# A change to a kernel

A Trainium2 kernel in Tile for eight cores. Each change is traced through the code before it is run; then its result is given, and at the end why.

## The inputs

From the reference program:

~~~python
D_MODEL = 1024
BATCH = 1
SEQ = 1024
DEPTH = 1
HEAD_DIM = 64
N_HEADS_MIX = 8
BRANCH_WIDTH = N_HEADS_MIX * HEAD_DIM
N_BRANCHES = 3
IDX_HEADS = 16
IDX_DIM = 64
TOPK_MAX = 256
Q_BLOCK = 128
D_FF = 4 * D_MODEL
LN_EPS = 1e-5
DEEPNORM_ALPHA = (2.0 * DEPTH) ** 0.25
DEEPNORM_BETA = (8.0 * DEPTH) ** -0.25
FORGET_BIAS_MEAN = 3.0
IN_SIZES = (
    BRANCH_WIDTH, BRANCH_WIDTH, BRANCH_WIDTH,
    IDX_HEADS * IDX_DIM, IDX_DIM, IDX_HEADS,
    BRANCH_WIDTH, BRANCH_WIDTH, BRANCH_WIDTH,
    N_HEADS_MIX,
    BRANCH_WIDTH, BRANCH_WIDTH, BRANCH_WIDTH,
    N_BRANCHES * D_MODEL,
)
V_SECTIONS = (2, 8, 12)
IN_COLS = sum(IN_SIZES)
kernel_name = 'hybrid_dsa_fox_stickbreak_gated_deepnorm'
_drawn_inputs = setup_float32
def setup_float32(seed: int = 0) -> dict:
    key = jax.random.key(0)
    ks = jax.random.split(key, 12)
    x = jax.random.normal(ks[0], (BATCH, SEQ, D_MODEL), jnp.float32)
    sec_keys = jax.random.split(ks[1], len(IN_SIZES))
    secs = []
    for i, size in enumerate(IN_SIZES):
        sc = D_MODEL ** -0.5 * (DEEPNORM_BETA if i in V_SECTIONS else 1.0)
        secs.append(jax.random.normal(sec_keys[i], (DEPTH, D_MODEL, size), jnp.float32) * sc)
    w_in = jnp.concatenate(secs, axis=-1)
    b_forget = FORGET_BIAS_MEAN + 0.5 * jax.random.normal(ks[2], (DEPTH, N_HEADS_MIX), jnp.float32)
    w_branch = jax.random.normal(ks[3], (DEPTH, N_BRANCHES, BRANCH_WIDTH, D_MODEL), jnp.float32) * (BRANCH_WIDTH ** -0.5 * DEEPNORM_BETA)
    w_out = jax.random.normal(ks[4], (DEPTH, D_MODEL, D_MODEL), jnp.float32) * (D_MODEL ** -0.5 * DEEPNORM_BETA)
    ln1_g = 1.0 + 0.05 * jax.random.normal(ks[5], (DEPTH, D_MODEL), jnp.float32)
    ln1_b = 0.02 * jax.random.normal(ks[6], (DEPTH, D_MODEL), jnp.float32)
    w_ff1 = jax.random.normal(ks[7], (DEPTH, D_MODEL, D_FF), jnp.float32) * (D_MODEL ** -0.5 * DEEPNORM_BETA)
    w_ff2 = jax.random.normal(ks[8], (DEPTH, D_FF, D_MODEL), jnp.float32) * (D_FF ** -0.5 * DEEPNORM_BETA)
    ln2_g = 1.0 + 0.05 * jax.random.normal(ks[9], (DEPTH, D_MODEL), jnp.float32)
    ln2_b = 0.02 * jax.random.normal(ks[10], (DEPTH, D_MODEL), jnp.float32)
    return {'x': x, 'w_in': w_in, 'b_forget': b_forget, 'w_branch': w_branch, 'w_out': w_out,
            'ln1_g': ln1_g, 'ln1_b': ln1_b, 'w_ff1': w_ff1, 'w_ff2': w_ff2,
            'ln2_g': ln2_g, 'ln2_b': ln2_b}
def setup_float32(seed=0):
    import zlib
    import numpy as np
    out = dict(_drawn_inputs(seed))
    spreads = {}
    factors = {'b_forget': 64.0, 'ln1_b': 2.736, 'ln2_b': 2.924}
    for name, (base, spread) in spreads.items():
        noise = np.random.default_rng([zlib.crc32(name.encode()), seed]).standard_normal(out[name].shape)
        drawn = base * np.exp(spread * noise) if base else spread * noise
        out[name] = __import__('jax').numpy.asarray(drawn.astype(out[name].dtype))
    for name, factor in factors.items():
        out[name] = (out[name] * factor).astype(out[name].dtype)
    return out
def setup_inputs():
    return {k: jnp.asarray(v).astype(jnp.bfloat16) for k, v in setup_float32(0).items()}
~~~

## The kernel

This version passes the check below. Parts that the changes do not touch are left out, as marked.

~~~python
import concourse.bass as bass
from concourse import mybir
from concourse.replica_groups import get_cc_xor_peer_info
BF = mybir.dt.bfloat16
F32 = mybir.dt.float32
ACT = mybir.ActivationFunctionType
ALU = mybir.AluOpType
AX = mybir.AxisListType
ET = mybir.EngineType
NEG = -1.0e30
ALPHA = 2.0 ** 0.25
EPS = 1e-5
N_BIS = 13
GROUPS = [list(range(8))]
def input_shard_spec():
    return {}
def kernel(tc, ins, outs):
    nc = tc.nc
    out = outs[0]
    x = ins["x"][0]
    w_in = ins["w_in"][0]
    w_branch = ins["w_branch"][0]
    pid = nc.partition_id()
    SYNC = mybir.DependencyInfo(mybir.DependencyClass.Sync, mybir.DependencyReason.DATA)
    dsp = bass.ds
    def wait_for(later, earlier):
        tc.add_manual_dep(later.ins, earlier.ins.name, SYNC, reason="prefetch order")
    from contextlib import ExitStack
    with ExitStack() as ctx:
        sb = ctx.enter_context(tc.sbuf_pool(name="sb", bufs=1))
        ps = ctx.enter_context(tc.psum_pool(name="ps", bufs=1))
        nc.scalar.preload_act_table_set("softplus")
        ctx.enter_context(tc.manual_schedule(engines={ET.PE, ET.DVE, ET.Activation}))
        def T(name, shape, dt=BF, tag=None, bufs=1):
            return sb.tile(list(shape), dt, name=name, tag=tag or name, bufs=bufs)
        def big(name):
            return ps.tile([128, 1024], F32, name=name, tag="pbig", bufs=1)
        def sm(name, shape=(128, 512), dt=F32):
            return ps.tile(list(shape), dt, name=name, tag="psm", bufs=6)
        def kslice(w, lo, n):
            return w[:, lo : lo + n].rearrange("(t p) c -> p t c", p=128)
        def headcols(base, n=64):
            return w_in[:, dsp(pid * n + base, n)].rearrange("(t p) c -> p t c", p=128)
        def exchange(dst, src, stream, gather=False):
            with tc.collective(replica_groups=GROUPS, shared_outs=[dst], sems=1, stream=stream) as cc:
                (recv,) = cc.sems
                if gather:
                    inc = cc.remote_dma_broadcast_einops(dst, src, remote_sem=recv, repeat="R p f -> S p R f")
                else:
                    inc = cc.remote_dma_broadcast_einops(dst, src, remote_sem=recv, rearrange="R p S f -> S p R f")
                cc.wait_inc(recv, inc, acquire=[dst])
        def mm(out_, lhsT, rhs, start, stop):
            return nc.tensor.matmul(out_, lhsT=lhsT, rhs=rhs, start=start, stop=stop, skip_group_check=True)
        wsm = T("wsm", [128, 8, 1112], tag="S3")
        WKI, WQK, WV, WG = 0, 128, 512, 728
# ... lines 56 to 69 left out
        xloads.append(nc.sync.dma_start(out=xown[:], in_=x[dsp(pid * 128, 128), :]))
# ... lines 71 to 78 left out
        xloads.append(nc.sync.dma_start(out=bfb[:], in_=ins["b_forget"][0].partition_broadcast(128)))
        def select(t_, op, fill, base, pattern, mult):
            nc.gpsimd.affine_select(out=t_, in_=t_, compare_op=op, fill=fill, base=base, pattern=pattern,
                                    channel_multiplier=mult)
# ... lines 83 to 94 left out
        def warm(k):
            wu = sm("wu")
            for _ in range(k):
                nc.tensor.matmul(wu[:], lhsT=wz[:, 0:128], rhs=wz[:], start=True, stop=True)
        warm(9)
        xT = T("xT", [128, 8, 8, 128], tag="S2")
        def x_T(t):
            pt = sm("pt", (128, 1024), BF)
            for d in range(8):
                nc.tensor.transpose(pt[:, d * 128 : d * 128 + 128], xs[:, t, d * 128 : d * 128 + 128], ident)
            ptv = pt[:].rearrange("p (d s) -> p d s", d=8)
            nc.vector.tensor_copy(out=xT[:, t, 0:5], in_=ptv[:, 0:5])
            nc.scalar.copy(out=xT[:, t, 5:8], in_=ptv[:, 5:8])
        qis = T("qis", [128, 8, 128], tag="C3")
        qiT = T("qiT", [128, 8, 128], tag="A2")
        def qi_quarter(n):
            pq = sm("pqi", (128, 256))
            for d in range(8):
                mm(pq[:], wqi[:, d], xT[:, 2 * n : 2 * n + 2, d], d == 0, d == 7)
            nc.scalar.copy(out=qis[:, 2 * n : 2 * n + 2].rearrange("p a b -> p (a b)"), in_=pq[:])
        kio = T("kio", [128, 128], tag="kio")
        kiT = T("kiT", [128, 8, 128], tag="KIT")
# ... lines 117 to 130 left out
        exchange(qiT[:], qis[:], "idx")
        pk = sm("pki", (128, 128))
        for d in range(8):
            nc.tensor.matmul(pk[:], lhsT=wsm[:, d, WKI : WKI + 128], rhs=xoT[:, d], start=d == 0, stop=d == 7)
        nc.vector.tensor_copy(out=kio[:], in_=pk[:])
        exchange(kiT[:], kio[:], "ki", gather=True)
        pw = sm("pw", (128, 16))
        for d in range(8):
            nc.tensor.matmul(pw[:], lhsT=xoT[:, d], rhs=wsm[:, d, WV + 200 : WV + 216], start=d == 0, stop=d == 7)
# ... lines 140 to 142 left out
        for h in range(16):
            (nc.vector if h < 6 else nc.gpsimd).tensor_scalar(out=dg[:, h], in0=ident, scalar1=wi[:, h : h + 1],
                                                              scalar2=None, op0=ALU.mult)
        powt = T("powt", [128, N_BIS + 1], F32)
        for j in range(N_BIS + 1):
            nc.gpsimd.memset(powt[:, j : j + 1], 2.0 ** -(j + 1))
        def aug(name):
            t_ = T(name, [128, 1024])
            nc.gpsimd.memset(t_[64:128], 0.0)
            return t_
        QF, KF, QA, KA, QS, KS = [aug(n) for n in ("QF", "KF", "QA", "KA", "QS", "KS")]
        nc.gpsimd.memset(QF[64:80], 1.0)
# ... lines 155 to 157 left out
        nc.gpsimd.memset(vall[:, 0, :, 64:65], 1.0)
        vf, vs = [vall[:, j] for j in range(2)]
        fw = T("fw", [128, 8, 8], F32)
        VAall = T("VAall", [128, 8, 512], tag="S4")
        def v_proj(t2):
            pv = sm("pv", (128, 400))
            for i in range(2):
                t = 2 * t2 + i
                for d in range(8):
                    ticks.append(mm(pv[:, 200 * i : 200 * i + 200], xT[:, t, d],
                                    wsm[:, d, WV : WV + 200], d == 0, d == 7))
            pvv = pv[:].rearrange("p (i c) -> p i c", i=2)
            ts = slice(2 * t2, 2 * t2 + 2)
            nc.scalar.copy(out=fw[:, ts], in_=pvv[:, :, 192:200])
            nc.scalar.copy(out=va[:, ts], in_=pvv[:, :, 0:64])
            for b_ in range(2):
                nc.scalar.copy(out=vall[:, b_, ts, 0:64], in_=pvv[:, :, 64 + 64 * b_ : 128 + 64 * b_])
        ticks = []
        st = T("st", [128, 16], F32)
        psc = [sm("psc%d" % n) for n in range(2)]
        pairs = [(n, hp) for n in range(2) for hp in range(8)]
        rls = {}
        extrema = []
        def dots(i):
            n, hp = pairs[i]
            rl = T("rl", [128, 2, 512], tag="rl", bufs=4)
            rls[i] = rl
            two = i % 3 != 2
            p = None if two else big("pd")
            pds = [sm("pd%d" % o) for o in range(2)] if two else [p[:, 0:512], p[:, 512:1024]]
            for o in range(2):
                ticks.append(mm(pds[o][:] if two else pds[o], qiT[64 * o : 64 * o + 64, hp],
                                kiT[64 * o : 64 * o + 64, 4 * n : 4 * n + 4].rearrange("p a b -> p (a b)"), True, True))
            if two:
                nc.vector.tensor_scalar(out=rl[:, 0], in0=pds[0][:], scalar1=0.0, scalar2=None, op0=ALU.max)
                if extrema:
                    extrema.pop(0)()
                nc.scalar.activation(out=rl[:, 1], in_=pds[1][:], func=ACT.Relu)
            else:
                nc.scalar.activation(out=rl[:].rearrange("p a b -> p (a b)"), in_=p[:], func=ACT.Relu)
        def acc(i):
            n, hp = pairs[i]
            for o in range(2):
                h = 2 * hp + o
                nc.tensor.matmul(psc[n][:], lhsT=dg[:, h], rhs=rls[i][:, o], start=h == 0, stop=h == 15)
            if hp == 7:
                for col, op in ((12 + n, ALU.min), (2 + n, ALU.max)):
                    extrema.append(lambda col=col, op=op: nc.vector.tensor_reduce(
                        out=st[:, col : col + 1], in_=psc[n][:], axis=AX.X, op=op))
        v_proj(0)
        for i in range(3):
            dots(i)
            if i == 0:
                dots0 = ticks[-1]
                for ld in xloads:
                    wait_for(ld, dots0)
# ... lines 214 to 221 left out
        class _Later:
            def __getattr__(self, nm):
                def call(*a_, **k_):
                    i = getattr(nc.gpsimd, nm)(*a_, **k_)
                    wait_for(i, dots0)
                    return i
                return call
        gp = _Later()
        def gsel(t_, op, fill_, base, pattern, mult):
            gp.affine_select(out=t_, in_=t_, compare_op=op, fill=fill_, base=base, pattern=pattern,
                             channel_multiplier=mult)
        ngD = T("ngD", [128, 128])
# ... lines 234 to 278 left out
        aI = T("aI", [128, 2, 128])
        gp.tensor_scalar(out=aI[:, 0], in0=ident, scalar1=1.1875, scalar2=None, op0=ALU.mult)
        gp.tensor_scalar(out=aI[:, 1], in0=ident, scalar1=ALPHA - 1.1875, scalar2=None, op0=ALU.mult)
        mhalf = T("mhalf", [128, 1], F32)
        gp.memset(mhalf[:], -0.5)
# ... lines 284 to 286 left out
        def headqk(j, qt, kt_):
            for n in range(2):
                ns = slice(n * 512, n * 512 + 512)
                p = sm("pqk")
                for d in range(8):
                    ticks.append(mm(p[:], wsm[:, d, WQK + 128 * j : WQK + 128 * j + 128], xT[:, 4 * n : 4 * n + 4, d], d == 0, d == 7))
                nc.scalar.activation(out=qt[0:64, ns], in_=p[0:64], func=ACT.Copy, scale=0.125)
                nc.scalar.copy(out=kt_[0:64, ns], in_=p[64:128])
        headqk(1, QF, KF)
        QAo = T("QAo", [128, 8, 128], tag="B2")
# ... lines 297 to 309 left out
        headqk(2, QS, KS)
        pc = sm("pc", (128, 8))
        nc.tensor.matmul(pc[:], lhsT=utri[:], rhs=sp[:], start=True, stop=False)
        nc.tensor.matmul(pc[:], lhsT=onesf[:], rhs=pre[:], start=False, stop=True)
        negc = T("negc", [128, 8], F32)
        nc.scalar.copy(out=negc[:], in_=pc[:])
        def rows_split(src, eng, nm):
            hb = T("hb" + nm, [128, 8])
            h16 = T("h16" + nm, [128, 16], F32)
            eng.tensor_copy(out=hb[:], in_=src)
            eng.tensor_copy(out=h16[:, 0:8], in_=hb[:])
            eng.tensor_tensor(out=h16[:, 8:16], in0=src, in1=hb[:], op=ALU.subtract)
            return h16
        def rows_T(h16):
            pT = sm("pT", (16, 128))
            nc.tensor.transpose(pT[:], h16[:], identf[:])
            return pT
        def rows_put(pT, dst, p0):
            rw = T("rw%d" % p0, [128, 128])
            nc.scalar.copy(out=rw[p0 : p0 + 16], in_=pT[:])
            nc.gpsimd.tensor_tensor(out=dst[p0 : p0 + 16].rearrange("p (a b) -> p a b", a=8),
                                    in0=rw[p0 : p0 + 16].unsqueeze(1).to_broadcast([16, 8, 128]),
                                    in1=blk2[p0 : p0 + 16].unsqueeze(2).to_broadcast([16, 8, 128]), op=ALU.mult)
        h16c = rows_split(negc[:], nc.gpsimd, "c")
        lps = T("lps", [128, 12, 512], tag="S8")
        def stick_z(pz, c, kt, q0, last):
            diag = kt >= 4 * c
            mm(pz[:, q0:512], KS[:, kt * 128 : kt * 128 + 128], QS[:, 512 * c + q0 : 512 * c + 512], True,
               last and not diag)
            if diag:
                mm(pz[:, q0 : q0 + 128], ident, ngTs[:], False, last)
        for c in range(2):
            for kt in reversed(range(4 * c + 4)):
                q0 = max(0, kt - 4 * c) * 128
                pz = sm("pzs")
                stick_z(pz, c, kt, q0, True)
                nc.scalar.activation(out=lps[:, 4 * c + kt, q0:512], in_=pz[:, q0:512], func=ACT.Softplus)
        sc = T("sc", [128, 1024], F32, tag="F4")
        junk = T("junk", [128, 1024], tag="rl", bufs=4)
        cnt = T("cnt", [128, N_BIS], F32)
        cl = T("cl", [128, N_BIS], F32)
# ... lines 351 to 357 left out
        V = nc.vector
# ... lines 359 to 363 left out
        V.tensor_tensor(out=st[:, 1:2], in0=st[:, 3:4], in1=st[:, 0:1], op=ALU.subtract)
        V.tensor_scalar(out=steps[:], in0=powt[:], scalar1=st[:, 1:2], scalar2=None, op0=ALU.mult)
        V.tensor_copy(out=mid[:, 0:1], in_=steps[:, 0:1])
        V.tensor_scalar(out=junk[:], in0=sc[:], scalar1=mid[:, 0:1], scalar2=None, op0=ALU.is_ge, op1=ALU.add,
                        accum_out=cnt[:, 0:1])
        nc.gpsimd.tensor_tensor(out=base[:, 0:1], in0=mid[:, 0:1], in1=steps[:, 1:2], op=ALU.subtract)
# ... lines 370 to 372 left out
            if j < N_BIS - 1:
                V.scalar_tensor_tensor(out=junk[:], in0=sc[:], scalar=dlt[:, j : j + 1],
                                       in1=base[:, j : j + 1].to_broadcast([128, 1024]), op0=ALU.subtract,
                                       op1=ALU.is_ge, accum_out=cnt[:, j + 1 : j + 2])
                nc.gpsimd.tensor_tensor(out=mid[:, j + 1 : j + 2], in0=base[:, j : j + 1], in1=dlt[:, j : j + 1], op=ALU.add)
                nc.gpsimd.tensor_tensor(out=base[:, j + 1 : j + 2], in0=mid[:, j + 1 : j + 2],
                                        in1=steps[:, j + 2 : j + 3], op=ALU.subtract)
            else:
                V.tensor_tensor(out=mid[:, j + 1 : j + 2], in0=base[:, j : j + 1], in1=dlt[:, j : j + 1], op=ALU.add)
        lastm, lasts = mid[:, N_BIS : N_BIS + 1], steps[:, N_BIS : N_BIS + 1]
        V.tensor_tensor(out=st[:, 6:7], in0=lastm, in1=lasts, op=ALU.add)
        vv = T("vv", [128, 1024], F32, tag="H4")
        V.scalar_tensor_tensor(out=cl[:], in0=cnt[:], scalar=255.5, in1=cnt[:], op0=ALU.is_lt, op1=ALU.mult)
        V.scalar_tensor_tensor(out=vv[:], in0=sc[:], scalar=st[:, 6:7], in1=sc[:], op0=ALU.is_lt, op1=ALU.mult)
        V.tensor_tensor(out=st[:, 5:6], in0=lastm, in1=lasts, op=ALU.subtract)
        V.tensor_reduce(out=st[:, 7:8], in_=cl[:], axis=AX.X, op=ALU.max)
        V.max(out=v8[:], in_=vv[:])
        V.tensor_scalar(out=st[:, 8:9], in0=st[:, 7:8], scalar1=-1.0, scalar2=256.0, op0=ALU.mult, op1=ALU.add)
        V.tensor_scalar(out=st[:, 9:10], in0=st[:, 8:9], scalar1=8.0, scalar2=None, op0=ALU.min)
        V.scalar_tensor_tensor(out=oh[:], in0=io8[:], scalar=st[:, 9:10], in1=v8[:], op0=ALU.is_equal, op1=ALU.mult,
                               accum_out=st[:, 10:11])
        V.tensor_tensor(out=st[:, 11:12], in0=st[:, 10:11], in1=st[:, 5:6], op=ALU.max)
        V.tensor_scalar(out=nmo[:], in0=sc[:], scalar1=st[:, 11:12], scalar2=NEG, op0=ALU.is_lt, op1=ALU.mult)
        OFS = T("OFS", [128, 8, 128], tag="C3")
        gs = T("gs", [128, 8, 384], tag="W8")
        gt = T("gt", [128, 8, 384])
        sstate = {}
        def stick_a(c, kt):
            def go():
                nk = 4 * c + 4
                if kt == nk - 1:
                    sstate[c] = [sm("pos", (128, 256)), None, None]
                po, ls, lq0 = sstate[c]
                q0 = max(0, kt - 4 * c) * 128
                lp = lps[:, 4 * c + kt]
                pz = sm("pzs2")
                stick_z(pz, c, kt, q0, False)
                mm(pz[:, q0:512], ntri[:], lp[:, q0:512], False, ls is None)
                if ls is not None:
                    mm(pz[:, lq0:512], nones[:], ls[:, lq0:512], False, True)
                as_ = T("as_", [128, 512], tag="pf", bufs=4)
                sstate[c, kt] = (as_, q0)
                nc.scalar.activation(out=as_[:, q0:512], in_=pz[:, q0:512], func=ACT.Exp)
                if kt:
                    if ls is None:
                        nls = lp
                    else:
                        nls = T("nls", [128, 512], tag="nls%d" % c, bufs=2)
                        if q0 < lq0:
                            nc.gpsimd.tensor_copy(out=nls[:, q0:lq0], in_=lp[:, q0:lq0])
                        nc.gpsimd.tensor_tensor(out=nls[:, lq0:512], in0=ls[:, lq0:512], in1=lp[:, lq0:512], op=ALU.add)
                    sstate[c] = [po, nls, q0]
            return go
        def stick_b(c, kt):
            def go():
                po = sstate[c][0]
                as_, q0 = sstate[c, kt]
                for j in range(q0 // 128, 4):
                    ticks.append(mm(po[:, 64 * j : 64 * j + 64], as_[:, j * 128 : j * 128 + 128], vs[:, kt, 0:64],
                                    kt == 4 * c + 3, kt == 0 and j == 3))
                if kt == 0:
                    nc.scalar.copy(out=OFS[:, 4 * c : 4 * c + 4, 64:128], in_=po[:].rearrange("p (j d) -> p j d", j=4))
            return go
        fstate = {}
        def fox_a(c, kt):
            def go():
                if kt == 0:
                    fstate[c] = sm("pof", (128, 260))
                q0 = max(0, kt - 4 * c) * 128
                pz = sm("pzf")
                diag = kt >= 4 * c
                mm(pz[:, q0:512], KF[:, kt * 128 : kt * 128 + 128], QF[:, 512 * c + q0 : 512 * c + 512], True, not diag)
                if diag:
                    mm(pz[:, q0 : q0 + 128], ident, ngT[:], False, True)
                pf = T("pf", [128, 512], tag="pf", bufs=4)
                fstate[c, kt] = (pf, q0)
                nc.scalar.activation(out=pf[:, q0:512], in_=pz[:, q0:512], func=ACT.Exp)
            return go
        def fox_b(c, kt):
            def go():
                po = fstate[c]
                pf, q0 = fstate[c, kt]
                nk = 4 * c + 4
                pov = po[:].rearrange("p (j d) -> p j d", j=4)
                for j in range(q0 // 128, 4):
                    ticks.append(mm(pov[:, j], pf[:, j * 128 : j * 128 + 128], vf[:, kt], kt == 0 and j == 0,
                                    kt == nk - 1))
                if kt == nk - 1:
                    rc = T("rc", [128, 4], F32, tag="rc", bufs=2)
                    nc.vector.reciprocal(out=rc[:], in_=pov[:, :, 64])
                    nc.vector.tensor_tensor(out=OFS[:, 4 * c : 4 * c + 4, 0:64], in0=pov[:, :, 0:64],
                                            in1=rc[:].unsqueeze(2).to_broadcast([128, 4, 64]), op=ALU.mult)
            return go
        nf = T("nf", [128, 8], F32)
        nfp = T("nfp", [128, 4], F32)
        fox_jobs = []
        for r in range(8):
            w = 128 * (r + 1)
            for i, lo in enumerate(range(0, w, 512)):
                fox_jobs.append((r, i, lo, min(w, lo + 512)))
        def fox_max(job):
            r, i, lo, hi = job
            p = sm("pmf")
            diag = hi == 128 * (r + 1)
            mm(p[:, 0 : hi - lo], QF[:, r * 128 : r * 128 + 128], KF[:, lo:hi], True, not diag)
            if diag:
                mm(p[:, hi - lo - 128 : hi - lo], ident, ngD[:], False, True)
            dst = nf[:, r : r + 1] if r < 4 or i else nfp[:, r - 4 : r - 3]
            nc.vector.tensor_reduce(out=dst, in_=p[:, 0 : hi - lo], axis=AX.X, op=ALU.max, negate=True)
        def gate(t):
            pg = sm("pg")
            for d in range(8):
                ticks.append(mm(pg[:, 0:384], xT[:, t, d], wsm[:, d, WG : WG + 384], d == 0, d == 7))
            nc.scalar.activation(out=gs[:, t], in_=pg[:, 0:384], func=ACT.Tanh, scale=0.5)
        fill = []
        def fox_fin():
            V.tensor_tensor(out=nf[:, 4:8], in0=nf[:, 4:8], in1=nfp[:], op=ALU.min)
            sstate["h16f"] = rows_split(nf[:], nc.vector, "f")
        def fox_rows():
            rows_put(rows_T(sstate["h16f"]), QF, 96)
        def gate_send():
            exchange(gt[:], gs[:], "gate")
        NG = 5
        mx = [(0.25, lambda job=job: fox_max(job)) for job in fox_jobs]
        def maxima(k):
            for _ in range(k):
                if mx:
                    fill.append(mx.pop(0))
        for t in range(NG, 8):
            fill.append((1.58, lambda t=t: gate(t)))
            maxima(2)
        fill.append((0, gate_send))
        def weave(tiles, a, b, lag, ca, cb):
            for i in range(len(tiles) + lag):
                if a is stick_a:
                    maxima(1)
                    if i == 6:
                        fill.append((0, fox_fin))
                    if i == 9:
                        fill.append((0.1, fox_rows))
                if i < len(tiles):
                    fill.append((ca, a(*tiles[i])))
                if i >= lag:
                    fill.append((cb, b(*tiles[i - lag])))
        weave([(1, 7), (0, 3), (1, 6), (1, 5), (0, 2), (1, 4), (1, 3), (0, 1), (1, 2), (1, 1), (0, 0), (1, 0)],
              stick_a, stick_b, 3, 0.9, 0.12)
        weave([(0, 0), (0, 1), (0, 2), (0, 3)] + [(1, k) for k in range(8)], fox_a, fox_b, 3, 0.35, 0.12)
        owed = [0.0]
        def run(us):
            owed[0] += us
            while fill and owed[0] > 0:
                cost, f = fill.pop(0)
                f()
                owed[0] -= cost
        OA2 = T("OA2", [128, 4, 128])
        OAq = T("OAq", [128, 8, 64])
        na = T("na", [128, 8], F32)
        sums = T("sums", [128, 8], F32)
        rca = T("rca", [128, 8], F32)
        poa = sm("poa")
        LS, P, PT = {}, {}, {}
        PT2 = T("PT2", [128, 2, 8, 128], tag="H4")
        def dsa_logits(h):
            p = big("pl")
            for n in range(2):
                ns = slice(n * 512, n * 512 + 512)
                ticks.append(mm(p[:, ns], QAo[:, h], KAall[:, h, ns], True, True))
            LS[h] = T("ls_", [128, 1024], F32, tag=("E4", "F4")[h % 2])
            nc.vector.tensor_tensor_reduce(out=LS[h][:], in0=p[:], in1=nmo[:], scale=-1.0, scalar=-NEG,
                                           op0=ALU.add, op1=ALU.min, accum_out=na[:, h : h + 1])
        def dsa_exp(h):
            P[h] = T("pa", [128, 1024], tag="rl", bufs=4)
            nc.scalar.activation(out=P[h][:], in_=LS[h][:], func=ACT.Exp, scale=-1.0, bias=na[:, h : h + 1],
                                 accum_out=sums[:, h : h + 1])
        def dsa_T(h):
            pt = sm("ptd", (128, 1024), BF)
            for kt in range(8):
                nc.tensor.transpose(pt[:, kt * 128 : kt * 128 + 128], P[h][:, kt * 128 : kt * 128 + 128], ident)
            PT[h] = PT2[:, h % 2]
            nc.vector.tensor_copy(out=PT[h].rearrange("p a b -> p (a b)"), in_=pt[:])
        def dsa_av(h):
            for kt in range(8):
                ticks.append(mm(poa[:, 64 * h : 64 * h + 64], PT[h][:, kt], VAall[:, h, 64 * kt : 64 * kt + 64],
                                h == 0 and kt == 0, h == 7 and kt == 7))
        def dsa_out(g):
            hs = slice(4 * g, 4 * g + 4)
            nc.vector.reciprocal(out=rca[:, hs], in_=sums[:, hs])
            nc.vector.tensor_tensor(out=OAq[:, hs], in0=poa[:, 256 * g : 256 * g + 256].rearrange("p (a b) -> p a b", a=4),
                                    in1=rca[:, hs].unsqueeze(2).to_broadcast([128, 4, 64]), op=ALU.mult)
        def dsa_outT(g):
            pt = sm("pto2", (128, 256), BF)
            for j in range(2):
                nc.tensor.transpose(pt[:, j * 128 : j * 128 + 128],
                                    OAq[:, 4 * g + 2 * j : 4 * g + 2 * j + 2].rearrange("p a b -> p (a b)"), ident)
            nc.vector.tensor_copy(out=OA2[:, 2 * g : 2 * g + 2].rearrange("p a b -> p (a b)"), in_=pt[:])
        OFq = T("OFq", [128, 8, 128], tag="A2")
        pTc = rows_T(h16c)
        rows_put(pTc, KF, 64)
        for t in range(NG):
            gate(t)
        dsa_logits(0)
        rem = sum(c_ for c_, _ in fill)
        share = rem / 12
        run(share)
        dsa_exp(0)
        for h in range(6):
            dsa_logits(h + 1)
            run(share if h < 5 else 1e9)
            if h == 5:
                exchange(OFq[:], OFS[:], "fs")
            dsa_T(h)
            dsa_exp(h + 1)
            if h < 5:
                run(share)
                dsa_av(h)
            if h == 3:
                dsa_out(0)
        def fetch(dst, src, at=None):
            i = nc.sync.dma_start(out=dst, in_=src)
            if at is not None:
                wait_for(i, ticks[min(at, len(ticks) - 1)])
            return i
        w1 = [T("w1_%d" % j, [128, 8, 1024], tag=tg) for j, tg in enumerate(("S7", "S8", "S4", "S2"))]
        w1s = ins["w_ff1"][0].rearrange("(t p) c -> p t c", p=128)
        wo = T("wo", [128, 8, 1024], tag="S6")
        wos = ins["w_out"][0].rearrange("(t p) c -> p t c", p=128)
        wbfs = T("wbfs", [128, 8, 1024], tag="S5")
        wba = T("wba", [128, 4, 1024], tag="W8")
        for j, p0 in ((1, 0), (2, 64)):
            for q in range(2):
                fetch(wbfs[p0 : p0 + 64, 4 * q : 4 * q + 4],
                      w_branch[j].rearrange("(h p) c -> p h c", p=64)[:, 4 * q : 4 * q + 4], 32)
        for q in range(4):
            fetch(wo[:, 2 * q : 2 * q + 2], wos[:, 2 * q : 2 * q + 2], 36 + q)
        for q in range(4):
            fetch(w1[0][:, 2 * q : 2 * q + 2], w1s[:, 2 * q : 2 * q + 2, 0:1024], 130 + 8 * q)
        for q in range(2):
            fetch(wba[:, 2 * q : 2 * q + 2], w_branch[0].rearrange("(h p) c -> p h c", p=128)[:, 2 * q : 2 * q + 2])
        for q in range(4):
            fetch(w1[3][:, 2 * q : 2 * q + 2], w1s[:, 2 * q : 2 * q + 2, 3072:4096])
        mg = [T("mg%d" % j, [128, 1024], tag="rl", bufs=4) for j in range(3)]
        def gated(p, br, n):
            nc.vector.scalar_tensor_tensor(out=mg[br][:, n * 512 : n * 512 + 512].rearrange("p (a b) -> p a b", a=4),
                                           in0=gt[:, 4 * n : 4 * n + 4, br * 128 : br * 128 + 128], scalar=1.0,
                                           in1=p.rearrange("p (a b) -> p a b", a=4), op0=ALU.add, op1=ALU.mult)
        pys = [sm("py%d" % n) for n in range(2)]
        def py_init(n):
            for i in range(2):
                mm(pys[n][:], aI[:, i], xown[:, n * 512 : n * 512 + 512], i == 0, False)
        OFSr = T("OFSr", [128, 8, 128], tag="QF")
        def merge_fs(n, pfs):
            for h in range(8):
                for o in range(2):
                    mm(pfs[o], OFSr[64 * o : 64 * o + 64, h], wbfs[64 * o : 64 * o + 64, h, n * 512 : n * 512 + 512],
                       h == 0, h == 7)
        py_init(0)
        dsa_av(5)
        dsa_logits(7)
        send_tick = ticks[-1]
        py_init(1)
        dsa_outT(0)
        dsa_T(6)
        dsa_exp(7)
        pt = sm("pto3", (128, 1024), BF)
        for h in range(8):
            nc.tensor.transpose(pt[:, h * 128 : h * 128 + 128], OFq[:, h], ident)
        nc.vector.tensor_copy(out=OFSr[:].rearrange("p a b -> p (a b)"), in_=pt[:])
        dsa_av(6)
        pfb = big("pfb")
        pfs = [pfb[:, 0:512], pfb[:, 512:1024]]
        merge_fs(0, pfs)
        dsa_T(7)
        for o in range(2):
            gated(pfs[o], 1 + o, 0)
        pfs = [sm("pfs%d" % o)[:] for o in range(2)]
        merge_fs(1, pfs)
        dsa_av(7)
        dsa_out(1)
        pub = big("pub")
        puas = [pub[:, 0:512], pub[:, 512:1024]]
        def up_a(js):
            for n in range(2):
                for j in js:
                    mm(puas[n], OA2[:, j], wba[:, j, n * 512 : n * 512 + 512], j == 0, j == 3)
        up_a((0, 1))
        dsa_outT(1)
        for o in range(2):
            gated(pfs[o], 1 + o, 1)
        ptm = [sm("ptm%d" % n) for n in range(2)]
        def mix(n, brs):
            for d in range(4):
                for i in brs:
                    mm(ptm[n][:, d * 128 : d * 128 + 128], mg[i][:, (4 * n + d) * 128 : (4 * n + d) * 128 + 128], ident,
                       i == 1 and d == 0, i == 0 and d == 3)
        mix(0, (1, 2))
        up_a((2, 3))
        for n in range(2):
            gated(puas[n], 0, n)
        mix(1, (1, 2))
        late = []
        w2 = []
        for j, tg in enumerate(("S3", "S1", "S5", "S6")):
            w2.append(T("w2_%d" % j, [128, 8, 1024], tag=tg))
            src = ins["w_ff2"][0][j * 1024 : (j + 1) * 1024].rearrange("(t p) c -> p t c", p=128)
            for q in range(4):
                late.append(fetch(w2[j][:, 2 * q : 2 * q + 2], src[:, 2 * q : 2 * q + 2]))
            if j == 0:
                for jj in (1, 2):
                    for q in range(4):
                        late.append(fetch(w1[jj][:, 2 * q : 2 * q + 2],
                                          w1s[:, 2 * q : 2 * q + 2, 1024 * jj : 1024 * jj + 1024]))
        for i in late[4:]:
            wait_for(i, send_tick)
        lng, lngi = [], []
        for nm, tg in (("ln1_g", "KF"), ("ln1_b", "QA"), ("ln2_g", "QS"), ("ln2_b", "KS")):
            t_ = T(nm, [128, 1024], tag=tg)
            lngi.append(nc.sync.dma_start(out=t_[:], in_=ins[nm][0].partition_broadcast(128)))
            lng.append(t_)
        for i in lngi:
            wait_for(i, send_tick)
        mT = T("mT", [128, 8, 128], tag="B2")
        for n in range(2):
            mix(n, (0,))
            nc.scalar.activation(out=mT[:, 4 * n : 4 * n + 4].rearrange("p a b -> p (a b)"), in_=ptm[n][:],
                                 func=ACT.Copy, scale=0.5)
        bs1 = T("bs1", [128, 2, 6], F32)
        def stats(bs, q, p, lo):
            nc.vector.bn_stats(out=bs[:, q], in_=p[:, lo : lo + 256])
        for n, ds_ in ((0, range(4)), (1, range(4)), (0, range(4, 8)), (1, range(4, 8))):
            for d in ds_:
                mm(pys[n][:], mT[:, d], wo[:, d, n * 512 : n * 512 + 512], False, d == 7)
            if 7 in ds_:
                nc.vector.bn_stats(out=bs1[:, n], in_=pys[n][:])
        def aggr(bs, nm):
            mv = T("mv" + nm, [128, 6], F32)
            nc.vector.bn_aggr(out=mv[:, 0:2], in_=bs[:])
            nc.vector.tensor_scalar(out=mv[:, 2:3], in0=mv[:, 1:2], scalar1=EPS, scalar2=None, op0=ALU.add)
            pw_ = nc.gpsimd.tensor_tensor(out=mv[:, 3:4], in0=mv[:, 2:3], in1=mhalf[:], op=ALU.pow)
            return mv, pw_
        gbT = T("gbT", [128, 2, 8], F32)
        nc.gpsimd.tensor_copy(out=gbT[:], in_=gbl[:])
        mv1, pow1 = aggr(bs1, "1")
        xn = T("xn", [128, 1024], tag="rl", bufs=4)
        nc.vector.tensor_scalar(out=mv1[:, 4:5], in0=mv1[:, 0:1], scalar1=-1.0, scalar2=None, op0=ALU.mult)
        nc.scalar.activation(out=xn[:, 512:1024], in_=pys[1][:], func=ACT.Identity, scale=1.0, bias=mv1[:, 4:5])
        nc.vector.tensor_scalar(out=xn[:, 0:512], in0=pys[0][:], scalar1=mv1[:, 0:1], scalar2=None, op0=ALU.subtract)
        for n in range(2):
            cs = slice(n * 512, n * 512 + 512)
            nc.vector.tensor_scalar(out=xn[:, cs], in0=xn[:, cs], scalar1=mv1[:, 3:4], scalar2=None, op0=ALU.mult)
        x1T = T("x1T", [128, 8, 128], tag="KA")
        warm(8)
        pts = []
        for n in range(2):
            pt = sm("ptx", (128, 512), BF)
            pts.append(pt)
            for j in range(4):
                d = 4 * n + j
                nc.tensor.transpose(pt[:, j * 128 : j * 128 + 128], xn[:, d * 128 : d * 128 + 128], ident)
        for n in range(2):
            for j in range(4):
# ... lines 733 to 741 left out
        nc.vector.tensor_tensor(out=x1b[:], in0=xn[:], in1=lng[0][:], op=ALU.mult)
        wait_for(nc.gpsimd.tensor_scalar(out=lng[1][:], in0=lng[1][:], scalar1=ALPHA, scalar2=None, op0=ALU.mult), pow1)
        nc.vector.scalar_tensor_tensor(out=x1b[:], in0=x1b[:], scalar=ALPHA, in1=lng[1][:], op0=ALU.mult, op1=ALU.add)
        hT = T("hT", [128, 32, 128], tag="W8")
        for g in range(8):
            ph = sm("ph")
            for d in range(8):
                for j in range(4):
                    f = 4 * g + j
                    mm(ph[:, j * 128 : j * 128 + 128], w1[f // 8][:, d, (f % 8) * 128 : (f % 8) * 128 + 128], x1T[:, d],
                       d == 0 and j == 0, d == 7 and j == 3)
            hr = T("hr", [128, 512], tag="pf", bufs=4)
            nc.scalar.activation(out=hr[:], in_=ph[:], func=ACT.Relu)
            nc.vector.tensor_tensor(out=hT[:, 4 * g : 4 * g + 4].rearrange("p a b -> p (a b)"), in0=hr[:], in1=hr[:],
# ... lines 756 to 758 left out
        for lo, n in ((0, 512), (512, 256), (768, 256)):
            p = sm("py2", (128, n))
            p2 += [p[:, l_ : l_ + 256] for l_ in range(0, n, 256)]
            mm(p[:], ident, x1b[:, lo : lo + n], True, False)
            for f in range(32):
                mm(p[:], hT[:, f], w2[f // 8][:, f % 8, lo : lo + n], False, f == 31)
            for l_ in range(0, n, 256):
                stats(bs2, (lo + l_) // 256, p, l_)
        mv2, _ = aggr(bs2, "2")
        xn2 = T("xn2", [128, 1024], tag="rl", bufs=4)
        ob = T("ob", [128, 1024], tag="C3")
        every = [T("every%d" % k, [128, 8, 256], tag=tg) for k, tg in enumerate(("S7", "S8", "S4", "S2"))]
        def centre(q):
            cs = slice(q * 256, q * 256 + 256)
            nc.vector.scalar_tensor_tensor(out=xn2[:, cs], in0=p2[q], scalar=mv2[:, 0:1], in1=lng[2][:, cs],
                                           op0=ALU.subtract, op1=ALU.mult)
        def finish(q):
            cs = slice(q * 256, q * 256 + 256)
            nc.vector.scalar_tensor_tensor(out=ob[:, cs], in0=xn2[:, cs], scalar=mv2[:, 3:4], in1=lng[3][:, cs],
                                           op0=ALU.mult, op1=ALU.add)
# ... lines 779 to 785 left out
        NP = 4
        W = 1024 // NP
# ... lines 788 to 806 left out
~~~

## The check

Each version is built for the chip and then run in the instruction-level simulator with its race detector on. The run must end, and the outputs must be finite and agree with the reference within bounds. A version can fail by a data race, a semaphore race, a deadlock, NaN or inf, wrong values, a read of memory that it has not written, or a refusal by the build. The simulator fills memory that was never written with NaN and refuses most reads of bytes that still belong to an earlier tile. Tile gives a tile its slot at its first write; tiles of one tag take their slots in the order in which the code first writes them, while other ready work may be reordered; a deadlock over slots is found when the kernel is built.

## Change 1, to the kernel above

~~~diff
--- before.py
+++ after.py
@@ -397,12 +397,13 @@
         gs = T("gs", [128, 8, 384], tag="W8")
         gt = T("gt", [128, 8, 384])
         sstate = {}
+        as2 = T("as2", [128, 2, 512], tag="KIT")
         def stick_a(c, kt):
             def go():
                 nk = 4 * c + 4
-                if kt == nk - 1:
-                    sstate[c] = [sm("pos", (128, 256)), None, None]
-                po, ls, lq0 = sstate[c]
+                if not sstate:
+                    sstate["po"] = sm("pos")
+                ls, lq0 = sstate.get(c, (None, None))
                 q0 = max(0, kt - 4 * c) * 128
                 lp = lps[:, 4 * c + kt]
                 pz = sm("pzs2")
@@ -410,7 +411,8 @@
                 mm(pz[:, q0:512], ntri[:], lp[:, q0:512], False, ls is None)
                 if ls is not None:
                     mm(pz[:, lq0:512], nones[:], ls[:, lq0:512], False, True)
-                as_ = T("as_", [128, 512], tag="pf", bufs=4)
+                sstate["n"] = sstate.get("n", 0) + 1
+                as_ = as2[:, sstate["n"] % 2]
                 sstate[c, kt] = (as_, q0)
                 nc.scalar.activation(out=as_[:, q0:512], in_=pz[:, q0:512], func=ACT.Exp)
                 if kt:
@@ -421,17 +423,18 @@
                         if q0 < lq0:
                             nc.gpsimd.tensor_copy(out=nls[:, q0:lq0], in_=lp[:, q0:lq0])
                         nc.gpsimd.tensor_tensor(out=nls[:, lq0:512], in0=ls[:, lq0:512], in1=lp[:, lq0:512], op=ALU.add)
-                    sstate[c] = [po, nls, q0]
+                    sstate[c] = (nls, q0)
             return go
         def stick_b(c, kt):
             def go():
-                po = sstate[c][0]
+                po = sstate["po"]
                 as_, q0 = sstate[c, kt]
                 for j in range(q0 // 128, 4):
-                    ticks.append(mm(po[:, 64 * j : 64 * j + 64], as_[:, j * 128 : j * 128 + 128], vs[:, kt, 0:64],
-                                    kt == 4 * c + 3, kt == 0 and j == 3))
-                if kt == 0:
-                    nc.scalar.copy(out=OFS[:, 4 * c : 4 * c + 4, 64:128], in_=po[:].rearrange("p (j d) -> p j d", j=4))
+                    i = 4 * c + j
+                    ticks.append(mm(po[:, 64 * i : 64 * i + 64], as_[:, j * 128 : j * 128 + 128], vs[:, kt, 0:64],
+                                    i == 7 and kt == 7, c == 1 and kt == 0 and j == 3))
+                if c == 1 and kt == 0:
+                    nc.scalar.copy(out=OFS[:, :, 64:128], in_=po[:].rearrange("p (j d) -> p j d", j=8))
             return go
         fstate = {}
         def fox_a(c, kt):
@@ -500,23 +503,32 @@
                     fill.append(mx.pop(0))
         for t in range(NG, 8):
             fill.append((1.58, lambda t=t: gate(t)))
-            maxima(2)
+            maxima(3)
         fill.append((0, gate_send))
-        def weave(tiles, a, b, lag, ca, cb):
+        def chain(tiles, a, b, lag, ca, cb):
+            r = []
             for i in range(len(tiles) + lag):
-                if a is stick_a:
-                    maxima(1)
-                    if i == 6:
-                        fill.append((0, fox_fin))
-                    if i == 9:
-                        fill.append((0.1, fox_rows))
+                step = []
+                if i >= lag:
+                    step.append((cb, b(*tiles[i - lag])))
                 if i < len(tiles):
-                    fill.append((ca, a(*tiles[i])))
-                if i >= lag:
-                    fill.append((cb, b(*tiles[i - lag])))
-        weave([(1, 7), (0, 3), (1, 6), (1, 5), (0, 2), (1, 4), (1, 3), (0, 1), (1, 2), (1, 1), (0, 0), (1, 0)],
-              stick_a, stick_b, 3, 0.9, 0.12)
-        weave([(0, 0), (0, 1), (0, 2), (0, 3)] + [(1, k) for k in range(8)], fox_a, fox_b, 3, 0.35, 0.12)
+                    step.append((ca, a(*tiles[i])))
+                r.append(step)
+            return r
+        fox = chain([(0, 0), (0, 1), (0, 2), (0, 3)] + [(1, k) for k in range(8)], fox_a, fox_b, 3, 0.35, 0.12)
+        stick = chain([(1, 7), (0, 3), (1, 6), (1, 5), (0, 2), (1, 4), (1, 3), (0, 1), (1, 2), (1, 1), (0, 0), (1, 0)],
+                      stick_a, stick_b, 2, 0.9, 0.12)
+        for i, step in enumerate(stick):
+            maxima(1)
+            if i == 3:
+                fill.append((0, fox_fin))
+            if i == 6:
+                fill.append((0.1, fox_rows))
+            fill += step
+            if i > 6 and fox:
+                fill += fox.pop(0)
+        for step in fox:
+            fill += step
         owed = [0.0]
         def run(us):
             owed[0] += us
@@ -544,12 +556,12 @@
             P[h] = T("pa", [128, 1024], tag="rl", bufs=4)
             nc.scalar.activation(out=P[h][:], in_=LS[h][:], func=ACT.Exp, scale=-1.0, bias=na[:, h : h + 1],
                                  accum_out=sums[:, h : h + 1])
-        def dsa_T(h):
+        def dsa_T(h, evac=nc.vector.tensor_copy):
             pt = sm("ptd", (128, 1024), BF)
             for kt in range(8):
                 nc.tensor.transpose(pt[:, kt * 128 : kt * 128 + 128], P[h][:, kt * 128 : kt * 128 + 128], ident)
             PT[h] = PT2[:, h % 2]
-            nc.vector.tensor_copy(out=PT[h].rearrange("p a b -> p (a b)"), in_=pt[:])
+            evac(out=PT[h].rearrange("p a b -> p (a b)"), in_=pt[:])
         def dsa_av(h):
             for kt in range(8):
                 ticks.append(mm(poa[:, 64 * h : 64 * h + 64], PT[h][:, kt], VAall[:, h, 64 * kt : 64 * kt + 64],
@@ -559,12 +571,12 @@
             nc.vector.reciprocal(out=rca[:, hs], in_=sums[:, hs])
             nc.vector.tensor_tensor(out=OAq[:, hs], in0=poa[:, 256 * g : 256 * g + 256].rearrange("p (a b) -> p a b", a=4),
                                     in1=rca[:, hs].unsqueeze(2).to_broadcast([128, 4, 64]), op=ALU.mult)
-        def dsa_outT(g):
+        def dsa_outT(g, evac=nc.vector.tensor_copy):
             pt = sm("pto2", (128, 256), BF)
             for j in range(2):
                 nc.tensor.transpose(pt[:, j * 128 : j * 128 + 128],
                                     OAq[:, 4 * g + 2 * j : 4 * g + 2 * j + 2].rearrange("p a b -> p (a b)"), ident)
-            nc.vector.tensor_copy(out=OA2[:, 2 * g : 2 * g + 2].rearrange("p a b -> p (a b)"), in_=pt[:])
+            evac(out=OA2[:, 2 * g : 2 * g + 2].rearrange("p a b -> p (a b)"), in_=pt[:])
         OFq = T("OFq", [128, 8, 128], tag="A2")
         pTc = rows_T(h16c)
         rows_put(pTc, KF, 64)
@@ -625,11 +637,11 @@
                 for o in range(2):
                     mm(pfs[o], OFSr[64 * o : 64 * o + 64, h], wbfs[64 * o : 64 * o + 64, h, n * 512 : n * 512 + 512],
                        h == 0, h == 7)
+        dsa_logits(7)
         py_init(0)
-        dsa_av(5)
-        dsa_logits(7)
         send_tick = ticks[-1]
         py_init(1)
+        dsa_av(5)
         dsa_outT(0)
         dsa_T(6)
         dsa_exp(7)
@@ -638,24 +650,23 @@
             nc.tensor.transpose(pt[:, h * 128 : h * 128 + 128], OFq[:, h], ident)
         nc.vector.tensor_copy(out=OFSr[:].rearrange("p a b -> p (a b)"), in_=pt[:])
         dsa_av(6)
+        pfs = [sm("pfs%d" % o)[:] for o in range(2)]
+        merge_fs(0, pfs)
+        dsa_T(7, nc.scalar.copy)
+        for o in range(2):
+            gated(pfs[o], 1 + o, 0)
         pfb = big("pfb")
         pfs = [pfb[:, 0:512], pfb[:, 512:1024]]
-        merge_fs(0, pfs)
-        dsa_T(7)
-        for o in range(2):
-            gated(pfs[o], 1 + o, 0)
-        pfs = [sm("pfs%d" % o)[:] for o in range(2)]
         merge_fs(1, pfs)
         dsa_av(7)
         dsa_out(1)
-        pub = big("pub")
-        puas = [pub[:, 0:512], pub[:, 512:1024]]
-        def up_a(js):
-            for n in range(2):
-                for j in js:
-                    mm(puas[n], OA2[:, j], wba[:, j, n * 512 : n * 512 + 512], j == 0, j == 3)
-        up_a((0, 1))
-        dsa_outT(1)
+        puas = [sm("pua%d" % n)[:] for n in range(2)]
+        def up_a(n, js):
+            for j in js:
+                mm(puas[n], OA2[:, j], wba[:, j, n * 512 : n * 512 + 512], j == 0, j == 3)
+        for n in range(2):
+            up_a(n, (0, 1))
+        dsa_outT(1, nc.scalar.copy)
         for o in range(2):
             gated(pfs[o], 1 + o, 1)
         ptm = [sm("ptm%d" % n) for n in range(2)]
@@ -665,8 +676,8 @@
                     mm(ptm[n][:, d * 128 : d * 128 + 128], mg[i][:, (4 * n + d) * 128 : (4 * n + d) * 128 + 128], ident,
                        i == 1 and d == 0, i == 0 and d == 3)
         mix(0, (1, 2))
-        up_a((2, 3))
         for n in range(2):
+            up_a(n, (2, 3))
             gated(puas[n], 0, n)
         mix(1, (1, 2))
         late = []
~~~

### Trace

1. The diff in order:
 - `as2`, [128, 2, 512] bf16 on tag KIT, replaces four-deep `as_` tiles on tag pf.
 - `stick_a`/`stick_b`: one `pos` accumulator of 512 fp32 replaces two of 256. The start and stop flags change, and one copy goes into `OFS`.
 - `maxima(2)` becomes `maxima(3)`. `weave` becomes `chain`, stick lag is 2, b is placed before a, fox steps are mixed in from i = 7, and `fox_fin` and `fox_rows` move to i = 3 and 6.
 - `dsa_T`/`dsa_outT` take an evacuation argument. The last call of each goes to ScalarE.
 - Tail: `dsa_logits(7)` comes first and `dsa_av(5)` after `py_init(1)`. `pfs` for n = 0 is in psm and for n = 1 in pbig. `puas` moves from pbig to psm, and `up_a` is split by n.

2. State keys. `if not sstate:` must fire exactly once, before any read of `sstate["po"]`. The first fill entry to touch `sstate` is `stick_a(1, 7)`, since gates and maxima do not, and `fox_fin` comes at i = 3. Then `sstate["po"]`, "n", the integers 0 and 1, the tuples and "h16f" are distinct keys. For (1,7) and (0,3), `sstate.get(c, (None, None))` gives None, so `ls is None` ends the pz group at the ntri matmul. For (1,6) it gives (lp, 384). At kt = 0 no update occurs and none is read later.

3. Is the merged accumulator zeroed once, and before all else? The start flag is `i == 7 and kt == 7`. The first b is (1,7): q0 = 384, so j runs only over 3, i = 7, start true. The Trainium skill's PSUM page says such a matmul clears the bits of the whole 2 KiB bank on the quadrants written; M is 128, so all four. Next, (0,3) writes only i = 3, bit clear, overwrite. (1,6) writes i = 6 (overwrite) and i = 7 (add). Middle trip (1,3): q0 = 0, i = 4..7, with i = 4 still clear after kt = 7..4 wrote 7; 6,7; 5..7; 4..7, so (1,4) already overwrote i = 4 and (1,3) adds. (0,0) is q0 = 0, i = 0..3, with i = 0 overwritten and the rest added. No second start can occur because kt = 7 appears once.

4. End of that accumulator: the last tile is (1,0), which carries stop at j = 3 and issues the copy. (0,0) is the tile before it, so all eight 64-column pieces are complete. `po[:]` as (j=8, d=64) is 512 columns against `OFS[:, :, 64:128]`, 8 × 64. The fox halves write columns 0:64, so the two do not overlap. The `exchange(OFq[:], OFS[:], "fs")` follows `run(1e9)`, which empties fill.

5. Do two `as2` halves suffice at lag 2? Tile number i (from 0) takes half (i+1) % 2. Step 0: a0 into half 1. Step 1: a1 into half 0. Step 2: b0 reads half 1, then a2 writes half 1. Step 7: b5 reads half 0, then a7 writes half 0. Step 13: b11 reads half 0 alone. Each read precedes its overwrite in code order, and Tile draws the write-after-read edge. Had a come before b, it would have failed; `step.append((cb, b(...)))` is first. Columns read start at q0, the same as written.

6. Tag KIT. `kiT` is [128, 8, 128] bf16, 2048 bytes per partition; `as2` is 2 × 512 × 2 = 2048. Its last printed readers are the `dots` matmuls, all feeding the scores and so issued long before the first stick Exp. Remote writes into `kiT` ended at `cc.wait_inc(... acquire=[dst])`, ahead of those reads. Whether another tile on KIT sits in the left-out lines does not show.

7. Maxima counts: r = 0..3 give 4 jobs, r = 4..7 two each, 12 in all. Gates take 9, stick steps 0, 1, 2 take 3. `fox_fin` at i = 3 therefore follows the last job. `fox_rows` at i = 6 precedes the first fox step at i = 7, and every `fox_max` read of QF precedes the write of QF rows 96 on. Fox has 12 + 3 = 15 steps: 7 popped for i = 7..13, 8 appended by the last loop. None is lost.

8. pf now serves only fox, then `hr`. At lag 3 with b first, at most three are live out of four.

9. Can psm's six slots deadlock inside the weave? Long-lived: `poa`, `pos`, one `pof`. `pof` of c = 1 is first written by `fox_b(1,0)`, the step after `fox_b(0,3)`, whose DVE reads release the old one. Even counted double that is four, leaving two for pzs2, pzf, pmf, pT, pg or ptd, each read in the entry that writes it. No cycle forms.

10. Tail slots, by first write: `poa`, py0, py1 held; pto2, ptd, pto3 pass through the other three. Then pfs0, pfs1 and ptd(7) fill them: six, with pto3 freed by the OFSr copy issued before. The gated calls free pfs0 and pfs1, and ScalarE frees ptd. pua0, pua1, pto2 take these three. ptm0 needs a seventh: `dsa_out(1)`, already issued, frees `poa`. ptm1 takes pto2's after `nc.scalar.copy`. DVE order is gated n = 0, `dsa_out(1)`, gated n = 1, gated puas; each waits on earlier PE work.

11. pbig: pl(7) is freed by its tensor_tensor_reduce, then pfb follows, freed by gated n = 1. The two row tiles of `merge_fs` stay in separate banks, as pfb is two banks and each psm tile one. `up_a` opens a group per bank with j == 0, pauses, and resumes; mix goes to other banks.

12. `PT2`: `dsa_T(6)` writes half 0 after av(4); `dsa_av(5)` reads half 1 before `dsa_T(7)` rewrites it, and av(6) also precedes T(7). `OAq` for g = 0 comes from `dsa_out(0)` at h = 3, so moving av(5) leaves it intact. mg1 first needs a rl slot when P[4] and P[5] have been transposed. ScalarE may read bf16 in PSUM and write SBUF.

13. `send_tick`: `py_init` appends no tick, so `ticks[-1]` is again the last logits(7) matmul; later loads still carry tile dependences on their slots. The fetch indices up to 154 fall among ticks before the reordered part.

14. Weighing: nothing traced ends in a fault. The riskiest access is the shared `pos` bank, closed by `i == 7 and kt == 7` running first; next the two-half `as2`, closed by b preceding a. The residue is the unprinted use of tag KIT. The forecast is a pass.

Verdict before the run: it passes the check (chance of passing: 88 in 100).

### Result

The version passed the check.

## Why change 1 passed

A near version deadlocked:

~~~text
concourse.bass_interp.DeadlockException: Deadlock detected!
Tile pf_1284 (needed by I-1285, InstActivation from kernel.py::449) is waiting for a slot of tag 'pf' (without tag= or offset=, a tile's tag is its name) of pool 'sb' (bufs=4); all of that tag's slots are held by as__1244, as__1273, pf_1238, pf_1255.
Tile pof_1234 (needed by I-1316, InstMatmult from kernel.py::53) is waiting for a slot of tag 'psm' of pool 'ps' (bufs=6); all of that tag's slots are held by poa_918, pos_1085, pos_1095, pzf_1281, pzf_1311, pzs2_1286.
If the tiles on a line above must be live at the same time, raise bufs= for their tag or give some of them another tag.
[cut]
~~~

From that version to this one:

~~~diff
--- before.py
+++ after.py
@@ -398,10 +398,11 @@
         gt = T("gt", [128, 8, 384])
         sstate = {}
+        as2 = T("as2", [128, 2, 512], tag="KIT")
         def stick_a(c, kt):
             def go():
                 nk = 4 * c + 4
-                if kt == nk - 1:
-                    sstate[c] = [sm("pos", (128, 256)), None, None]
-                po, ls, lq0 = sstate[c]
+                if not sstate:
+                    sstate["po"] = sm("pos")
+                ls, lq0 = sstate.get(c, (None, None))
                 q0 = max(0, kt - 4 * c) * 128
                 lp = lps[:, 4 * c + kt]
@@ -411,5 +412,6 @@
                 if ls is not None:
                     mm(pz[:, lq0:512], nones[:], ls[:, lq0:512], False, True)
-                as_ = T("as_", [128, 512], tag="pf", bufs=4)
+                sstate["n"] = sstate.get("n", 0) + 1
+                as_ = as2[:, sstate["n"] % 2]
                 sstate[c, kt] = (as_, q0)
                 nc.scalar.activation(out=as_[:, q0:512], in_=pz[:, q0:512], func=ACT.Exp)
@@ -422,15 +424,16 @@
                             nc.gpsimd.tensor_copy(out=nls[:, q0:lq0], in_=lp[:, q0:lq0])
                         nc.gpsimd.tensor_tensor(out=nls[:, lq0:512], in0=ls[:, lq0:512], in1=lp[:, lq0:512], op=ALU.add)
-                    sstate[c] = [po, nls, q0]
+                    sstate[c] = (nls, q0)
             return go
         def stick_b(c, kt):
             def go():
-                po = sstate[c][0]
+                po = sstate["po"]
                 as_, q0 = sstate[c, kt]
                 for j in range(q0 // 128, 4):
-                    ticks.append(mm(po[:, 64 * j : 64 * j + 64], as_[:, j * 128 : j * 128 + 128], vs[:, kt, 0:64],
-                                    kt == 4 * c + 3, kt == 0 and j == 3))
-                if kt == 0:
-                    nc.scalar.copy(out=OFS[:, 4 * c : 4 * c + 4, 64:128], in_=po[:].rearrange("p (j d) -> p j d", j=4))
+                    i = 4 * c + j
+                    ticks.append(mm(po[:, 64 * i : 64 * i + 64], as_[:, j * 128 : j * 128 + 128], vs[:, kt, 0:64],
+                                    i == 7 and kt == 7, c == 1 and kt == 0 and j == 3))
+                if c == 1 and kt == 0:
+                    nc.scalar.copy(out=OFS[:, :, 64:128], in_=po[:].rearrange("p (j d) -> p j d", j=8))
             return go
         fstate = {}
@@ -507,13 +510,13 @@
             for i in range(len(tiles) + lag):
                 step = []
+                if i >= lag:
+                    step.append((cb, b(*tiles[i - lag])))
                 if i < len(tiles):
                     step.append((ca, a(*tiles[i])))
-                if i >= lag:
-                    step.append((cb, b(*tiles[i - lag])))
                 r.append(step)
             return r
         fox = chain([(0, 0), (0, 1), (0, 2), (0, 3)] + [(1, k) for k in range(8)], fox_a, fox_b, 3, 0.35, 0.12)
         stick = chain([(1, 7), (0, 3), (1, 6), (1, 5), (0, 2), (1, 4), (1, 3), (0, 1), (1, 2), (1, 1), (0, 0), (1, 0)],
-                      stick_a, stick_b, 3, 0.9, 0.12)
+                      stick_a, stick_b, 2, 0.9, 0.12)
         for i, step in enumerate(stick):
             maxima(1)
~~~

The break could come from slots once fox steps run between stick steps. The near run shows it. `as_` and `pf` shared four pf slots, and with `a` issued before `b` at lag 3 the fox matmul `fox_b(0, 0)` was issued after the Exps of three stick and four fox tiles that nothing had yet consumed, seven tiles on four slots. The message shows the four held: as__1244, as__1273, pf_1238, pf_1255. I-1285 waits for pf_1284. Fox starts at i = 7, so pf_1238 and pf_1255 are fox tiles 0 and 1, and the two as_ tiles are stick tiles 8 and 9 (from 0), whose `stick_b` comes later on PE than I-1316. I-1316 needs pof_1234, but psm holds poa, two pos, two pzf and pzs2; those last three await Exps queued at or behind I-1285. That is the cycle.

Here `as2 = T("as2", [128, 2, 512], tag="KIT")` takes stick out of pf. The `b` entry placed first leaves three fox tiles on four slots, so no fox Exp issued ahead of a `fox_b` waits for that `fox_b` or its pof. One `sm("pos")` frees a psm slot. Lag 2 with `b` first makes two `as2` halves enough. The single start at `i == 7 and kt == 7` runs first, as the skill's bank-wide bit clearing needs.

The kernel before change 1 kept the same pf sharing safely, because its two `weave` calls ran stick to its end before fox. The slot rule comes from the message and the check's text.

On a chip. No chip run of this version is shown, and a pass in the simulator leaves that open.

The trace in hindsight. Steps 8 and 9 decided it: three fox tiles on four pf slots, and poa, pos and at most two pof on six psm slots. Step 5 rightly found that `b` before `a` protects two `as2` halves. Step 14 ranked the `pos` bank as riskiest; the near run's failure was over slots.

Step 3 is false in "i = 4 still clear after kt = 7..4": (1,4) has q0 = 0 and writes i = 4, as the same sentence then says. Its conclusion holds.

Step 13 rests on left-out lines: printed calls before the reordered part do not show enough ticks for index 154. Step 6 left other KIT users open; the pass shows no conflict in the simulator.

To carry over. When two software-pipelined chains are interleaved, count for each shared tag the tiles written before the first consumer in PE order, and check that the consumer's own accumulator can get a slot without any of those evacuations waiting.
